# A change to a kernel

A Trainium2 kernel in Tile. Each change is traced through the code before it is run; then its result is given, and at the end why.

## The inputs

From the reference program:

~~~python
D_MODEL = 1024
BATCH = 1
SEQ = 128
DEPTH = 2
DEC_BATCH = 1
DEC_SEQ = 256
PAST_LEN = 128
GRID_W = 64
DN_HEADS = D_MODEL // 128
DN_DK = 128
DN_DV = 128
DN_CHUNK = 64
CONV_K = 3
SC_WIDTH = D_MODEL
ATT_HEADS = D_MODEL // 128
ATT_KV_HEADS = ATT_HEADS // 4
HEAD_DIM = 128
Q_BLOCK = 128
ROPE_THETA = 10000.0
MLP_HIDDEN = 4 * D_MODEL
N_BRANCH = 3
RMS_EPS = 1e-6
IN_SIZES = (DN_HEADS * DN_DK, DN_HEADS * DN_DK, DN_HEADS * DN_DV, DN_HEADS * DN_DV, 2 * DN_HEADS, 2 * DN_HEADS, SC_WIDTH, SC_WIDTH, SC_WIDTH, ATT_HEADS * HEAD_DIM, ATT_KV_HEADS * HEAD_DIM, ATT_KV_HEADS * HEAD_DIM, N_BRANCH * D_MODEL)
IN_TOTAL = sum(IN_SIZES)
kernel_name = "hybrid_flow_prefix_trunk_step"
~~~

The reference program's inputs, by name, type and shape:

~~~text
x_prompt: float32 [1, 128, 1024]
x_sample: float32 [1, 256, 1024]
cache_k: float32 [1, 2, 128, 2, 128]
cache_v: float32 [1, 2, 128, 2, 128]
state_dn: float32 [1, 2, 2, 8, 128, 128]
c: float32 [1, 1024]
c_ctx: float32 [1024]
w_mod: float32 [2, 1024, 6144]
b_mod: float32 [2, 6144]
g_pre_mix: float32 [2, 1024]
g_post_mix: float32 [2, 1024]
g_pre_mlp: float32 [2, 1024]
g_post_mlp: float32 [2, 1024]
w_in: float32 [2, 1024, 11808]
w_conv_dn: float32 [2, 3, 3072]
a_log: float32 [2, 2, 8]
dt_bias: float32 [2, 2, 8]
g_dn_out: float32 [2, 128]
w_conv_sc: float32 [2, 3, 1024]
g_q: float32 [2, 128]
g_k: float32 [2, 128]
w_br_dn: float32 [2, 1024, 1024]
w_br_sc: float32 [2, 1024, 1024]
w_br_att: float32 [2, 1024, 1024]
w_out: float32 [2, 1024, 1024]
w_mlp_up: float32 [2, 1024, 4096]
w_mlp_down: float32 [2, 4096, 1024]
~~~

## The kernel

This version passes the check below. Parts that the changes do not touch are left out, as marked.

~~~python
from contextlib import ExitStack
import numpy as np
import concourse.bass as bass
import concourse.tile as tile
from concourse import mybir
F32 = mybir.dt.float32
F32R = mybir.dt.float32r
AF = mybir.ActivationFunctionType
ALU = mybir.AluOpType
AX = mybir.AxisListType
ADD, SUB, MUL = ALU.add, ALU.subtract, ALU.mult
P = 128
L = 2
H = 8
T = 384
EPS = 1e-6
STREAMS = ((0, 128), (128, 384))
CW = 1088
W_DK, W_DQ, W_DV, W_SB, W_SCG, W_SX, W_MG = 0, 8, 16, 24, 32, 40, 48
W_BRDN, W_BRSC, W_BRATT, W_OUT, W_UP, W_DOWN = 72, 80, 88, 96, 104, 136
NW = 168
SHARE = 4
def build(tc, aps):
    nc = tc.nc
    PE, ACT, DVE, POOL, SP = nc.tensor, nc.scalar, nc.vector, nc.gpsimd, nc.sync
    top = ExitStack()
    const = top.enter_context(tc.tile_pool(name="const", bufs=1))
    wp = top.enter_context(tc.tile_pool(name="wp", bufs=3))
    hp = top.enter_context(tc.tile_pool(name="hp", bufs=1))
    tr = top.enter_context(tc.tile_pool(name="tr", bufs=8))
    sm = top.enter_context(tc.tile_pool(name="sm", bufs=1))
# ... lines 32 to 34 left out
    def trt(name="tr"):
        return tr.tile([P, T], F32, tag="tr", name=name)
    def mmtile():
        return pmm.tile([P, 512], F32, tag="mm", name="mm")
    def axtile():
        return pax.tile([P, 512], F32, tag="ax", name="ax")
    ident = const.tile([P, P], F32, name="ident")
    ones = const.tile([P, P], F32, name="ones")
    utri = const.tile([P, P], F32, name="utri")
    ltri = const.tile([P, P], F32, name="ltri")
    sel = const.tile([P, 3, 3], F32, name="sel")
# ... lines 46 to 52 stand in the diff
    gn = const.tile([P, L, 4, 8], F32, name="gn")
    mod = const.tile([P, L, 6, 2, 8], F32, name="mod")
    gpre = const.tile([P, L, 2, 2, 8], F32, name="gpre")
    gpost = const.tile([P, L, 2, 2, 8], F32, name="gpost")
    cdn = const.tile([P, L, 24, 3], F32, name="cdn")
    csc = const.tile([P, L, 8, 3], F32, name="csc")
    gdn = const.tile([P, L], F32, name="gdn")
    gqc = const.tile([P, L], F32, name="gqc")
    alog = const.tile([P, L, 16], F32, name="alog")
# ... lines 62 to 64 left out
    xt = [hp.tile([P, T], F32, tag=f"xt{k}", name=f"xt{k}") for k in range(8)]
    ot = [hp.tile([P, T], F32, tag=f"ot{k}", name=f"ot{k}") for k in range(8)]
    a_hi = [hp.tile([P, T], F32R, tag=f"ah{k}", name=f"ah{k}") for k in range(8)]
# ... lines 68 to 117 stand in the diff
            DVE.tensor_scalar(out=dg[:, t * P:(t + 1) * P], in0=ident, scalar1=y[:, t:t + 1], scalar2=None, op0=MUL)
        rb = axtile()
        for t in range(3):
            PE.matmul(rb[:, t * P:(t + 1) * P], lhsT=ones, rhs=dg[:, t * P:(t + 1) * P], start=True, stop=True)
# ... lines 122 to 128 stand in the diff
            wh, wl = hi[:, k * P:(k + 1) * P], lo[:, k * P:(k + 1) * P]
            PE.matmul(ps[:, :T], lhsT=wh, rhs=ah, start=first and k == 0, stop=False)
            PE.matmul(ps[:, :T], lhsT=wh, rhs=al, start=False, stop=False)
            PE.matmul(ps[:, :T], lhsT=wl, rhs=ah, start=False, stop=last and k == 7)
            if k in (2, 5):
                slot()
    hacts = list(zip(h_hi, h_lo))
    items = []
    threads = []
    done = set()
# ... lines 139 to 152 stand in the diff
        def run(_):
            while any(n not in done for n in names):
                slot()
        items.append(((), run))
    def DRAIN():
# ... lines 158 to 172 stand in the diff
        def half(kh):
# ... lines 174 to 181 stand in the diff
                        ah = h_hi[kk][:, t * P:(t + 1) * P]
                        al = h_lo[kk][:, t * P:(t + 1) * P]
                        wh, wl = hi[:, k * n:(k + 1) * n], lo[:, k * n:(k + 1) * n]
# ... lines 185 to 193 stand in the diff
    def setup():
        SP.dma_start(csil[:, :, 0:2], aps["cond"])
        for t_, n_ in ((sel, "sel"), (ident, "ident"), (bmod, "bmod"), (gn, "gn")):
            SP.dma_start(t_, aps[n_])
        POOL.memset(csil[:, :, 2:32], 0.0)
# ... lines 199 to 206 stand in the diff
        DVE.tensor_scalar(out=csil[:, :, 0:2], in0=th, scalar1=0.5, scalar2=None, op0=MUL)
    def late_consts():
        for t_, n_ in ((utri, "utri"), (ltri, "ltri"), (delta, "delta"), (rc, "rc"), (rs, "rs"), (cdn, "cdn"),
                       (csc, "csc"), (gdn, "gdn"), (gqc, "gqc")):
# ... lines 211 to 217 stand in the diff
                raw = ch[0]
                if k == 0:
                    st["ps"] = axtile()
                for j in range(4):
                    PE.matmul(st["ps"][32 * j:32 * j + 32, :256], lhsT=csil[:, k, :],
# ... lines 223 to 236 stand in the diff
                DVE.tensor_tensor(out=mod[:, l, piece, c, :].rearrange("p (j b) -> p j b", b=2),
                                  in0=v[:, c], in1=bm, op=ADD)
                i, kind = divmod(piece, 3)
                if kind == 1:
                    DVE.scalar_tensor_tensor(out=gpre[:, l, i, c, :], in0=mod[:, l, piece, c, :], scalar=1.0,
                                             in1=gn[:, l, 2 * i, :], op0=ADD, op1=MUL)
                elif kind == 2:
                    DVE.tensor_tensor(out=gpost[:, l, i, c, :], in0=mod[:, l, piece, c, :],
                                      in1=gn[:, l, 2 * i + 1, :], op=MUL)
        return [([("m", l, piece, k)], run_k(k)) for k in range(8)]
    def make_h(l, i, ps):
        rb = bcast_rsqrt(ps)
        for k in range(8):
            t = trt("ht")
            DVE.tensor_tensor(out=t, in0=rb[:, :T], in1=xt[k], op=MUL)
            for c, (a, b) in enumerate(STREAMS):
                DVE.tensor_scalar(out=t[:, a:b], in0=t[:, a:b], scalar1=gpre[:, l, i, c, k:k + 1],
                                  scalar2=mod[:, l, 3 * i, c, k:k + 1], op0=MUL, op1=ADD)
# ... lines 255 to 266 stand in the diff
        for k in range(8):
            DVE.tensor_tensor(out=ot[k], in0=rb[:, :T], in1=ot[k], op=MUL)
            (DVE if k % 2 else POOL).tensor_tensor(out=xt[k], in0=xt[k], in1=ot[k], op=ADD)
# ... lines 270 to 272 left out
    def layer(l):
        st = {}
# ... lines 275 to 284 left out
                xd = S["xdram"] = dram.tile([P, 8, T], F32, name="xd")
# ... lines 286 to 288 left out
        def open_mixer():
            es = st["es"] = ExitStack()
            mk = lambda n, b=1: es.enter_context(tc.tile_pool(name=n + str(l), bufs=b))
            st["kq"] = mk("kq", 2)
            at = st["at"] = mk("at")
# ... lines 294 to 296 left out
            st["V"] = at.tile([P, 4, 2, P], F32, name="V")
            st["cq"] = at.tile([P, 2, P], F32, name="cq")
            st["sq"] = at.tile([P, 2, P], F32, name="sq")
# ... lines 300 to 307 left out
            POOL.tensor_tensor(out=st["sq"], in0=rs, in1=gq, op=MUL)
            st["bt"] = sm.tile([P, 2, 8, 3], F32, tag="bt", name="bt")
            st["z"] = sm.tile([P, 2, 8, 3], F32, tag="z", name="z")
# ... lines 311 to 387 stand in the diff
            eg = st["egc"] = C("egc")
            ACT.activation(out=eg, in_=gc, func=AF.Exp)
# ... lines 390 to 404 stand in the diff
                DVE.scalar_tensor_tensor(out=dst[:, a:b - 1], in0=src[:, a + 1:b], scalar=w[:, 2:3],
                                         in1=dst[:, a:b - 1], op0=MUL, op1=ADD)
        def evac_qkv(h, which):
# ... lines 408 to 422 stand in the diff
                for t in range(3):
                    PE.transpose(pt[:, t * P:(t + 1) * P], d[:, t * P:(t + 1) * P], ident)
                yield
# ... lines 426 to 433 stand in the diff
                if which > 0:
                    tok = kq.tile([P, 3, P], F32, tag="Kt" if which == 1 else "Vt", name="tok")
                    ACT.copy(tok.rearrange("p t d -> p (t d)"), pt[:, :T])
                    st[("", "Kt", "Vt")[which], h] = tok
# ... lines 438 to 456 stand in the diff
            KT, QT, ssk = st["KT", h], st["QT", h], st["ssk", h]
            gc, egc, bt = sel3(st["gc"], h), sel3(st["egc"], h), st["bt"][:, :, h, :]
            E = W("E", [2, 3, P], 2)
# ... lines 460 to 466 stand in the diff
            bc = lambda v: v.unsqueeze(1).to_broadcast([P, 2, 3])
            DVE.scalar_tensor_tensor(out=cM, in0=bt, scalar=-0.5, in1=bc(rk2), op0=MUL, op1=MUL)
            DVE.scalar_tensor_tensor(out=cV, in0=bt, scalar=0.25, in1=bc(rk), op0=MUL, op1=MUL)
            DVE.tensor_tensor(out=cS, in0=cM, in1=egc, op=MUL)
            yield
            yield
            for d in range(2):
                for t in range(3):
# ... lines 475 to 480 stand in the diff
            pg, pq = axtile(), axtile()
            for t in range(3):
                s = slice(t * P, (t + 1) * P)
# ... lines 484 to 488 left out
            M = W("M", [2, 3, P])
# ... lines 490 to 498 left out
            Mc, Pr, MB = (W(n, [2, 3, 32]) for n in ("Mc", "Pr", "MB"))
            Xc = W("Xc", [2, 3, 32], 2)
            Mr = W("Mr", [3, 32])
            for q in range(4):
                s = slice(32 * q, 32 * q + 32)
                POOL.tensor_copy(Mr[s, :, ::-1], M[s, 1, :, s])
# ... lines 505 to 513 stand in the diff
                POOL.memset(M[s, 0, :, 32 * q:], 0.0)
                POOL.memset(M[s, 1, :, :32 * q + 32], 0.0)
            for d in range(2):
# ... lines 517 to 524 stand in the diff
                DVE.tensor_reduce(out=f6(Xc)[:, :, i], in_=f6(Pr)[:, :, 0:i + 1], axis=AX.X, op=ADD)
                if i > 10 or i % 2 == 0:
                    yield
            st["dn", h] = (E, cS, cV, M, Xc)
        def delta_b(h):
            dn = st["dn"]
            W = lambda n, s, b=1: dn.tile([P] + s, F32, tag=n, name=n, bufs=b)
            E, cS, cV, M, Xc = st["dn", h]
            KT, QT, Kt, Vt, ssq = (st[n, h] for n in ("KT", "QT", "Kt", "Vt", "ssq"))
# ... lines 534 to 543 left out
            first, prompt, second = ((0, 1), (1, 2)), ((0, 0), (1, 0)), ((0, 2), (1, 1))
# ... lines 545 to 577 left out
            def solve(ps_):
# ... lines 579 to 587 left out
                for it in range(3):
# ... lines 589 to 595 left out
                    src = Y
# ... lines 597 to 606 left out
            S1 = W("S1", [2, P])
            for j, (d, t) in enumerate(first):
                DVE.scalar_tensor_tensor(out=S1[:, d, :], in0=S0[:, d, :], scalar=egl[:, d, t:t + 1],
# ... lines 610 to 617 stand in the diff
                yield
            po = axtile()
            for t in range(3):
# ... lines 621 to 623 left out
                if t:
                    for d in range(2):
                        Sx = S0 if (d, t) in first else S1
                        PE.matmul(s, lhsT=Qe[:, d, t - 1, :], rhs=Sx[:, d, :], start=False, stop=d == 1)
# ... lines 628 to 642 stand in the diff
                s = slice(t * P, (t + 1) * P)
                DVE.scalar_tensor_tensor(out=od[:, s], in0=po[:, s], scalar=r[:, t:t + 1],
                                         in1=sg[:, t, (h % 2) * P:(h % 2 + 1) * P], op0=MUL, op1=MUL)
            yield
            yield
            pt = axtile()
            for t in range(3):
                PE.transpose(pt[:, t * P:(t + 1) * P], od[:, t * P:(t + 1) * P], ident)
            yield
# ... lines 652 to 678 stand in the diff
                for hh in range(2):
                    PE.transpose(ps2[:, hh * P:(hh + 1) * P], qv[:, hh, :], ident)
# ... lines 681 to 702 stand in the diff
                    spawn(attn_tile(h, t, box), ("att", l, h, t))
                    yield
                    yield
# ... lines 706 to 708 left out
        def attn_tile(h, t, box):
            at = st["at"]
            hh, kv = h % 2, h // 4
            sc = st["qsc", h // 2][:, t, hh:hh + 1]
# ... lines 713 to 735 left out
        def attn_pv(h, box):
            kv = h // 4
# ... lines 738 to 740 left out
            po = axtile()
# ... lines 742 to 748 left out
        def evac_sc(f, which):
            def run(ps):
                kq = st["kq"]
# ... lines 752 to 803 stand in the diff
            FM(l, W_SB + f, hacts, evac_sc(f, 2))
        def qgroup(g):
            TM("q", l, g, 256, evac_q(g))
# ... lines 807 to 815 left out
        used, fi = 0, 0
        for h in range(9):
# ... lines 818 to 829 left out
                JOIN(("db", l, h - 1))
            if h < 8:
                if h < 7:
# ... lines 833 to 868 stand in the diff
        def evac_up(k):
# ... lines 870 to 878 stand in the diff
            w = W_DOWN + 4 * m + 2 * hf
            box = {}
            def run(j):
                def go(ch):
                    if j == 0:
# ... lines 884 to 897 stand in the diff
            for k in range(16):
                FM(l, W_UP + 16 * hf + k, hacts, evac_up(k))
# ... lines 900 to 907 stand in the diff
                residual(False)
                for k in range(8):
                    SP.dma_start(aps["y"][:, k, :], xt[k])
# ... lines 911 to 925 stand in the diff
    c = {"ident": np.eye(P, dtype=np.float32)}
    c["utri"] = (i[:, None] <= i[None, :]).astype(np.float32)
    c["ltri"] = (i[:, None] >= i[None, :]).astype(np.float32)
# ... lines 929 to 932 left out
    delta = np.zeros((P, 2, 3, 32), np.float32)
# ... lines 934 to 972 left out
    dq, dk, dv, dg, db, da, sb, scg, sx, aq, ak, av, mg = np.split(
        w, np.cumsum([1024, 1024, 1024, 1024, 16, 16, 1024, 1024, 1024, 1024, 256, 256]), axis=2)
# ... lines 975 to 986 left out
def kernel(**inputs):
# ... lines 988 to 990 left out
    arrays = {f"in_{k}": v for k, v in layout(inputs).items()}
    aps = {k[3:]: nc.dram_tensor(k, v.shape, mybir.dt.from_np(v.dtype), kind="ExternalInput").ap()
           for k, v in arrays.items()}
# ... lines 994 to 1000 stand in the diff
    return (y[:P].reshape(1, P, 1024), y[P:].reshape(1, 256, 1024),
            r["out_nk"].reshape(1, L, P, 2, P), r["out_nv"].reshape(1, L, P, 2, P),
            np.ascontiguousarray(r["out_ns"].transpose(0, 3, 1, 2, 4)).reshape(1, L, 2, 8, P, P))
~~~

## The check

Each version is built for the chip and then run in the instruction-level simulator with its race detector on. The run must end, and the outputs must be finite and agree with the reference within bounds. A version can fail by a data race, a semaphore race, a deadlock, NaN or inf, wrong values, a read of memory that it has not written, or a refusal by the build. The simulator fills memory that was never written with NaN and refuses most reads of bytes that still belong to an earlier tile. Tile gives a tile its slot at its first write; tiles of one tag take their slots in the order in which the code first writes them, while other ready work may be reordered; a deadlock over slots is found when the kernel is built.

## Change 1, to the kernel above

~~~diff
--- before.py
+++ after.py
@@ -46,7 +46,8 @@
     delta = const.tile([P, 2, 3, 32], F32, name="delta")
     rc = const.tile([P, 2, P], F32, name="rc")
     rs = const.tile([P, 2, P], F32, name="rs")
-    mhalf = const.tile([P, 48], F32, name="mhalf")
+    mhalf = const.tile([P, 6], F32, name="mhalf")
+    junk = const.tile([P, P], F32, name="junk")
     xe = const.tile([P, 2, 3, P], F32, name="xe")
     csil = const.tile([P, 8, 32], F32, name="csil")
     bmod = const.tile([P, L, 6, 8], F32, name="bmod")
@@ -68,50 +69,90 @@
     a_lo = [hp.tile([P, T], F32R, tag=f"al{k}", name=f"al{k}") for k in range(8)]
     aacts = list(zip(a_hi, a_lo))
     S = {}
-    fetched = {}
-    def fetch(key):
+    order, raws, parts = [], {}, {}
+    pipe = {"cur": -1, "dma": 0, "hi": 0, "lo": 0, "free": 0}
+    RAW, AHEAD = 3, 2
+    def chunk_source(key):
         kind = key[0]
         if kind == "w":
-            src, n = aps["wf"][key[1], key[2]], 1024
-        elif kind == "q":
-            src, n = aps["wq"][key[1], key[2], key[3]], 1024
-        elif kind == "g":
-            src, n = aps["wdg"][key[1], key[2], key[3]], 1024
-        elif kind == "k":
-            src, n = aps["wkv"][key[1], key[2], key[3]], 1088
-        else:
-            src, n = aps["wmod"][key[1], key[2], key[3]], 1024
-        raw = wp.tile([P, CW], F32, tag="wr", name="wr")
-        SP.dma_start(raw[:, :n], src)
-        if kind == "m":
-            fetched[key] = raw
-            return
-        hi = wp.tile([P, CW], F32R, tag="wh", name="wh")
-        lo = wp.tile([P, CW], F32R, tag="wl", name="wl")
-        ACT.copy(hi[:, :n], raw[:, :n])
-        S["nw"] = S.get("nw", 0) + 1
-        eng = POOL if SHARE and S["nw"] % SHARE == 0 else DVE
-        eng.tensor_tensor(out=lo[:, :n], in0=raw[:, :n], in1=hi[:, :n].bitcast(F32), op=SUB)
-        fetched[key] = (hi, lo)
-    def rsqrt(src, n, tag):
-        y = sm.tile([P, n], F32, tag=tag + "y", name=tag + "y", bufs=2)
+            return aps["wf"][key[1], key[2]], 1024
+        name = {"q": "wq", "g": "wdg", "k": "wkv", "m": "wmod"}[kind]
+        return aps[name][key[1], key[2], key[3]], 1088 if kind == "k" else 1024
+    def pipe_load():
+        while pipe["dma"] < min(len(order), pipe["free"] + RAW):
+            c = pipe["dma"]
+            src, n = chunk_source(order[c])
+            raws[c] = wp.tile([P, CW], F32, tag="wr", name="wr")
+            SP.dma_start(raws[c][:, :n], src)
+            pipe["dma"] += 1
+    def pipe_split():
+        for stage in ("hi", "lo"):
+            while pipe[stage] < len(order) and order[pipe[stage]][0] == "m":
+                if stage == "lo" or pipe["hi"] == pipe["lo"]:
+                    pipe[stage] += 1
+                    if stage == "hi":
+                        pipe["lo"] += 1
+                else:
+                    break
+        if pipe["lo"] < pipe["hi"]:
+            c = pipe["lo"]
+            n = chunk_source(order[c])[1]
+            hi, lo = parts[c]
+            S["nw"] = S.get("nw", 0) + 1
+            eng = POOL if SHARE and S["nw"] % SHARE == 0 else DVE
+            eng.tensor_tensor(out=lo[:, :n], in0=raws.pop(c)[:, :n], in1=hi[:, :n].bitcast(F32), op=SUB)
+            pipe["lo"] += 1
+            pipe["free"] += 1
+            return True
+        if pipe["hi"] < min(pipe["dma"], pipe["cur"] + AHEAD + 1):
+            c = pipe["hi"]
+            n = chunk_source(order[c])[1]
+            parts[c] = (wp.tile([P, CW], F32R, tag="wh", name="wh"), wp.tile([P, CW], F32R, tag="wl", name="wl"))
+            ACT.copy(parts[c][0][:, :n], raws[c][:, :n])
+            pipe["hi"] += 1
+            return True
+        return False
+    def pipe_take(c):
+        pipe["cur"] = c
+        pipe_load()
+        if order[c][0] == "m":
+            pipe["free"] += 1
+            return raws.pop(c)
+        while pipe["lo"] <= c:
+            pipe_split()
+            pipe_load()
+        return parts.pop(c)
+    def newton(y, src, n, tag):
         t = sm.tile([P, n], F32, tag=tag + "t", name=tag + "t", bufs=2)
-        POOL.tensor_tensor(out=y, in0=src, in1=mhalf[:, :n], op=ALU.pow)
         DVE.tensor_tensor(out=t, in0=y, in1=y, op=MUL)
         DVE.tensor_tensor(out=t, in0=t, in1=src, op=MUL)
         DVE.tensor_scalar(out=t, in0=t, scalar1=-0.5, scalar2=1.5, op0=MUL, op1=ADD)
         DVE.tensor_tensor(out=y, in0=y, in1=t, op=MUL)
+    def rsqrt(src, n, tag):
+        y = sm.tile([P, n], F32, tag=tag + "y", name=tag + "y", bufs=3)
+        POOL.tensor_tensor(out=y, in0=src, in1=mhalf[:, :n], op=ALU.pow)
+        yield
+        newton(y, src, n, tag)
         return y
-    def stats(src, k, ps):
+    def rsqrt_now(src, n, tag):
+        y = sm.tile([P, n], F32, tag=tag + "y", name=tag + "y", bufs=3)
+        POOL.tensor_tensor(out=y, in0=src, in1=mhalf[:, :n], op=ALU.pow)
+        newton(y, src, n, tag)
+        return y
+    def square(src):
         sq = trt("sq")
         ACT.activation(out=sq, in_=src, func=AF.Square)
+        return sq
+    def stat_mm(sq, k, ps):
         for t in range(3):
             PE.matmul(ps[:, 0:3], lhsT=sq[:, t * P:(t + 1) * P], rhs=sel[:, t, :],
                       start=k == 0 and t == 0, stop=k == 7 and t == 2)
+    def stats(src, k, ps):
+        stat_mm(square(src), k, ps)
     def bcast_rsqrt(ps):
         ms = sm.tile([P, 3], F32, tag="n_ms", name="n_ms", bufs=2)
         DVE.tensor_scalar(out=ms, in0=ps[:, 0:3], scalar1=EPS, scalar2=None, op0=ADD)
-        y = rsqrt(ms, 3, "n_")
+        y = rsqrt_now(ms, 3, "n_")
         dg = trt("dg")
         ACT.mul(dg[:, 0:P], ident, y[:, 0:1])
         for t in (1, 2):
@@ -122,7 +163,7 @@
         return rb
     def split(k, src):
         ACT.copy(a_hi[k], src)
-        POOL.tensor_tensor(out=a_lo[k], in0=src, in1=a_hi[k].bitcast(F32), op=SUB)
+        (POOL, DVE)[k % 2].tensor_tensor(out=a_lo[k], in0=src, in1=a_hi[k].bitcast(F32), op=SUB)
     def fm_mm(ps, w, acts, first=True, last=True):
         hi, lo = w
         for k, (ah, al) in enumerate(acts):
@@ -139,14 +180,16 @@
     def X(fn, *a):
         items.append(((), lambda _: fn(*a)))
     def slot():
+        pipe_split()
+        pipe_load()
         for th in list(threads):
             try:
                 next(th[0])
             except StopIteration:
                 threads.remove(th)
                 done.add(th[1])
-    def spawn(gen, name=None):
-        threads.append((gen, name))
+    def spawn(gen, name=None, front=False):
+        threads.insert(0 if front else len(threads), (gen, name))
     def START(name, gen, *a):
         items.append(((), lambda _: spawn(gen(*a), name)))
     def JOIN(*names):
@@ -158,15 +201,16 @@
         def run(_):
             while threads:
                 slot()
+            pipe_load()
         items.append(((), run))
     def G(keys, fn):
         items.append((tuple(keys), fn))
     def FM(l, row, acts, evac):
         def run(ch):
             ps = mmtile()
-            fm_mm(ps, ch[0], acts)
-            evac(ps)
+            fm_mm(ps, ch[0], acts() if callable(acts) else acts)
             slot()
+            spawn(evac(ps), front=True)
         G([("w", l, row)], run)
     def TM(kind, l, g, n, evac):
         st = {}
@@ -174,8 +218,10 @@
             def run(ch):
                 hi, lo = ch[0]
                 if kh == 0:
-                    st["ps"] = [mmtile() for _ in range(3)]
+                    st["ps"] = []
                 for t in range(3):
+                    if kh == 0:
+                        st["ps"].append(mmtile())
                     ps = st["ps"][t]
                     for k in range(4):
                         kk = kh * 4 + k
@@ -185,9 +231,9 @@
                         PE.matmul(ps[:, :n], lhsT=ah, rhs=wh, start=kk == 0, stop=False)
                         PE.matmul(ps[:, :n], lhsT=ah, rhs=wl, start=False, stop=False)
                         PE.matmul(ps[:, :n], lhsT=al, rhs=wh, start=False, stop=kk == 7)
+                    slot()
                     if kh == 1:
-                        evac(t, ps)
-                    slot()
+                        spawn(evac(t, ps), front=True)
             return run
         G([(kind, l, g, 0)], half(0))
         G([(kind, l, g, 1)], half(1))
@@ -199,8 +245,8 @@
         POOL.memset(mhalf, -0.5)
         POOL.memset(ones, 1.0)
         POOL.memset(xe, 0.0)
-        th = const.tile([P, 8, 2], F32, name="cth")
-        cr = const.tile([P, 8, 2], F32, name="craw")
+        th = trt("cth")[:, 0:16].rearrange("p (k c) -> p k c", c=2)
+        cr = trt("craw")[:, 0:16].rearrange("p (k c) -> p k c", c=2)
         DVE.tensor_copy(cr, csil[:, :, 0:2])
         ACT.activation(out=th, in_=cr, func=AF.Tanh, scale=0.5)
         DVE.scalar_tensor_tensor(out=th, in0=th, scalar=1.0, in1=cr, op0=ADD, op1=MUL)
@@ -211,7 +257,7 @@
             SP.dma_start(t_, aps[n_])
         for t_, n_ in ((alog, "alog"), (dtb, "dtb")):
             SP.dma_start(t_, aps[n_].partition_broadcast(P))
-    def modpiece(l, piece):
+    def modpiece(l, piece, slots=True):
         st = {}
         def run_k(k):
             def run(ch):
@@ -223,14 +269,21 @@
                               rhs=raw[:, j * 256:(j + 1) * 256], start=k == 0, stop=k == 7,
                               tile_position=(0, 32 * j))
                 if k == 7:
-                    done()
+                    if slots:
+                        spawn(finish())
+                    else:
+                        for _ in finish():
+                            pass
             return run
-        def done():
+        def finish():
+            yield
             row = trt("modrow")
             ACT.copy(row[:, :256], st["ps"][:, :256])
+            yield
             ps = axtile()
             for b in range(2):
                 PE.transpose(ps[:, b * P:(b + 1) * P], row[:, b * P:(b + 1) * P], ident)
+            yield
             v = ps[:, 0:256].rearrange("p (b j c) -> p c j b", b=2, j=4)
             bm = bmod[:, l, piece, :].rearrange("p (j b) -> p j b", b=2)
             for c in range(2):
@@ -255,12 +308,14 @@
             ACT.copy(h_hi[k], t)
             POOL.tensor_tensor(out=h_lo[k], in0=t, in1=h_hi[k].bitcast(F32), op=SUB)
     def post_evac(l, i, f, src):
-        if f == 0:
-            S["ss"] = axtile()
-        stats(src, f, S["ss"])
+        sq = square(src)
         for c, (a, b) in enumerate(STREAMS):
             DVE.tensor_scalar(out=ot[f][:, a:b], in0=src[:, a:b], scalar1=gpost[:, l, i, c, f:f + 1],
                               scalar2=None, op0=MUL)
+        yield
+        if f == 0:
+            S["ss"] = axtile()
+        stat_mm(sq, f, S["ss"])
     def residual(want_stats):
         rb = bcast_rsqrt(S["ss"])
         ps = axtile() if want_stats else None
@@ -311,77 +366,85 @@
         def rope(dst, t1, u):
             d, a, b = (v.rearrange("p n (x h m) -> p n x h m", x=2, h=2) for v in (dst, t1, u))
             for hf in range(2):
-                for n in range(dst.shape[1]):
-                    DVE.tensor_tensor(out=d[:, n, :, hf], in0=a[:, n, :, hf], in1=b[:, n, :, 1 - hf], op=ADD)
+                DVE.tensor_tensor(out=d[:, :, :, hf], in0=a[:, :, :, hf], in1=b[:, :, :, 1 - hf], op=ADD)
+        pair = lambda v: v[:, :256].rearrange("p (n d) -> p n d", n=2)
         def evac_k(t, ps):
             at = st["at"]
-            ss = at.tile([P, 2], F32, tag="kss", name="kss", bufs=2)
+            ss = at.tile([P, 2], F32, tag="kss", name="kss", bufs=3)
             for kv in range(2):
-                junk = trt("junk")
-                ACT.activation(out=junk[:, :P], in_=ps[:, kv * P:(kv + 1) * P], func=AF.Square,
-                               accum_out=ss[:, kv:kv + 1])
+                ACT.activation(out=junk, in_=ps[:, kv * P:(kv + 1) * P], func=AF.Square, accum_out=ss[:, kv:kv + 1])
+            ACT.activation(out=st["bt"][:, :, :, t], in_=ps[:, 256:272].rearrange("p (d h) -> p d h", d=2),
+                           func=AF.Tanh, scale=0.5)
             DVE.tensor_scalar(out=ss, in0=ss, scalar1=1.0 / P, scalar2=EPS, op0=MUL, op1=ADD)
-            r = rsqrt(ss, 2, "k_")
+            r = yield from rsqrt(ss, 2, "k_")
             kn = trt("kn")
-            knv = kn[:, :256].rearrange("p (n d) -> p n d", n=2)
+            knv = pair(kn)
             for kv in range(2):
                 DVE.scalar_tensor_tensor(out=knv[:, kv], in0=ps[:, kv * P:(kv + 1) * P], scalar=r[:, kv:kv + 1],
                                          in1=st["gkb"], op0=MUL, op1=MUL)
-            ACT.activation(out=st["bt"][:, :, :, t], in_=ps[:, 256:272].rearrange("p (d h) -> p d h", d=2),
-                           func=AF.Tanh, scale=0.5)
+            yield
             if t == 0:
                 SP.dma_start(aps["nk"][l], knv)
-                src = knv
             else:
-                t1 = trt("kt1")
-                u = trt("ku")
-                t1v, uv = (v[:, :256].rearrange("p (n d) -> p n d", n=2) for v in (t1, u))
+                t1v, uv = pair(trt("kt1")), pair(trt("ku"))
                 POOL.tensor_tensor(out=t1v, in0=knv, in1=rc[:, t - 1:t, :].to_broadcast([P, 2, P]), op=MUL)
                 DVE.tensor_tensor(out=uv, in0=knv, in1=rs[:, t - 1:t, :].to_broadcast([P, 2, P]), op=MUL)
+                yield
                 rope(knv, t1v, uv)
-                src = knv
+                yield
             ps2 = axtile()
             for kv in range(2):
-                PE.transpose(ps2[:, kv * P:(kv + 1) * P], src[:, kv, :], ident)
-            p2 = ps2[:, :256].rearrange("p (n d) -> p n d", n=2)
+                PE.transpose(ps2[:, kv * P:(kv + 1) * P], knv[:, kv, :], ident)
+            yield
+            p2 = pair(ps2)
             if t == 0:
                 ACT.mul(st["KTp"], p2, gqc[:, l:l + 1])
             else:
                 ACT.copy(st["KTs"][:, :, t * P:(t + 1) * P], p2)
+            done.add(("KT", l, t))
         def evac_v(t, ps):
-            ACT.copy(st["V"][:, t], ps[:, :256].rearrange("p (n d) -> p n d", n=2))
+            ACT.copy(st["V"][:, t], pair(ps))
             DVE.tensor_tensor(out=st["z"][:, :, :, t], in0=ps[:, 256:272].rearrange("p (d h) -> p d h", d=2),
                               in1=dtb[:, l, :].rearrange("p (d h) -> p d h", d=2), op=ADD)
             if t == 0:
+                yield
                 SP.dma_start(aps["nv"][l], st["V"][:, 0])
+            elif t == 2:
+                yield
+                spawn(gates())
         def gates():
             C = lambda n: sm.tile([P, 48], F32, tag=n, name=n)
             z = st["z"].rearrange("p d h t -> p (d h t)")
             bt = st["bt"].rearrange("p d h t -> p (d h t)")
             DVE.tensor_scalar(out=bt, in0=bt, scalar1=1.0, scalar2=None, op0=ADD)
             e, s, w, a = C("ge"), C("gs"), C("gw"), C("ga")
+            ea = sm.tile([P, 16], F32, name="gea")
+            ACT.activation(out=ea, in_=alog[:, l, :], func=AF.Exp)
             ACT.activation(out=e, in_=z, func=AF.Abs)
             ACT.activation(out=e, in_=e, func=AF.Exp, scale=-1.0)
+            yield
             DVE.tensor_scalar(out=s, in0=e, scalar1=2.0, scalar2=None, op0=ADD)
             DVE.reciprocal(out=s, in_=s)
             DVE.tensor_tensor(out=s, in0=s, in1=e, op=MUL)
             DVE.tensor_tensor(out=w, in0=s, in1=s, op=MUL)
             DVE.tensor_scalar(out=a, in0=w, scalar1=1.0 / 17, scalar2=None, op0=MUL)
+            yield
             for c in (15, 13, 11, 9, 7, 5, 3):
                 DVE.scalar_tensor_tensor(out=a, in0=a, scalar=1.0 / c, in1=w, op0=ADD, op1=MUL)
+            yield
             DVE.scalar_tensor_tensor(out=a, in0=a, scalar=1.0, in1=s, op0=ADD, op1=MUL)
             DVE.tensor_scalar(out=w, in0=z, scalar1=0.0, scalar2=None, op0=ALU.max)
             DVE.scalar_tensor_tensor(out=a, in0=a, scalar=2.0, in1=w, op0=MUL, op1=ADD)
-            ea = sm.tile([P, 16], F32, name="gea")
-            ACT.activation(out=ea, in_=alog[:, l, :], func=AF.Exp)
             g = sm.tile([P, 16, 3], F32, name="gg")
             DVE.scalar_tensor_tensor(out=g, in0=a.rearrange("p (x t) -> p x t", t=3), scalar=-1.0,
                                      in1=ea.unsqueeze(2).to_broadcast([P, 16, 3]), op0=MUL, op1=MUL)
+            yield
             gf = g.rearrange("p x t -> p (x t)")
             ps = axtile()
             PE.matmul(ps[:, 0:24], lhsT=utri, rhs=gf[:, 0:24], start=True, stop=True)
             PE.matmul(ps[:, 24:48], lhsT=ltri, rhs=gf[:, 24:48], start=True, stop=True)
             PE.matmul(ps[:, 48:96], lhsT=ones, rhs=gf, start=True, stop=True)
+            yield
             gc, dl, gl = C("gc"), C("dl"), C("gl")
             DVE.tensor_copy(gc, ps[:, 0:48])
             DVE.tensor_tensor(out=dl, in0=ps[:, 48:96], in1=gc, op=SUB)
@@ -390,15 +453,19 @@
             ACT.activation(out=dl, in_=dl, func=AF.Exp)
             ACT.activation(out=gl, in_=ps[:, 48:96], func=AF.Exp)
             st["gc"], st["edl"], st["egl"] = gc, dl, gl
+            yield
             ps2 = axtile()
             PE.transpose(ps2[:48, :P], gc, ident)
+            yield
             row = trt("grow")
             ACT.copy(row[:48, :P], ps2[:48, :P])
             scr = dram.tile([48, P], F32, name="scr")
+            yield
             SP.dma_start(scr, row[:48, :P])
             st["scr"] = scr
-        def conv(src, w, dst, c0):
+        def conv(src, w, dst):
             ACT.mul(dst, src, w[:, 1:2])
+            yield
             for a, b in STREAMS:
                 DVE.scalar_tensor_tensor(out=dst[:, a + 1:b], in0=src[:, a:b - 1], scalar=w[:, 0:1],
                                          in1=dst[:, a + 1:b], op0=MUL, op1=ADD)
@@ -408,15 +475,13 @@
             def run(ps):
                 kq = st["kq"]
                 c = trt("c")
-                conv(ps[:, :T], cdn[:, l, 8 * which + h, :], c, 0)
+                yield from conv(ps[:, :T], cdn[:, l, 8 * which + h, :], c)
+                yield
                 th = trt("th")
                 ACT.activation(out=th, in_=c, func=AF.Tanh, scale=0.5)
+                yield
                 d = trt("vt") if which == 2 else kq.tile([P, T], F32, tag=("QT", "KT")[which], name="QK")
                 DVE.scalar_tensor_tensor(out=d, in0=th, scalar=1.0, in1=c, op0=ADD, op1=MUL)
-                spawn(rest(d))
-            def rest(d):
-                kq = st["kq"]
-                yield
                 yield
                 yield
                 pt = axtile()
@@ -426,8 +491,7 @@
                 if which < 2:
                     ss = kq.tile([P, 3], F32, tag="ssq" if which == 0 else "ssk", name="ss")
                     for t in range(3):
-                        junk = trt("junk")
-                        ACT.activation(out=junk[:, :P], in_=pt[:, t * P:(t + 1) * P], func=AF.Square,
+                        ACT.activation(out=junk, in_=pt[:, t * P:(t + 1) * P], func=AF.Square,
                                        accum_out=ss[:, t:t + 1])
                     st[("QT", "KT")[which], h] = d
                     st[("ssq", "ssk")[which], h] = ss
@@ -438,19 +502,21 @@
             return run
         def evac_dg(g):
             def run(t, ps):
-                kq = st["kq"]
                 if t == 0:
-                    st["sg", g] = kq.tile([P, 3, 256], F32, tag="sg", name="sg", bufs=1)
+                    st["sg_", g] = st["kq"].tile([P, 3, 256], F32, tag="sg", name="sg", bufs=1)
                 th = trt("gth")
                 ACT.activation(out=th[:, :256], in_=ps[:, :256], func=AF.Tanh, scale=0.5)
-                DVE.scalar_tensor_tensor(out=st["sg", g][:, t, :], in0=th[:, :256], scalar=1.0, in1=ps[:, :256],
+                yield
+                DVE.scalar_tensor_tensor(out=st["sg_", g][:, t, :], in0=th[:, :256], scalar=1.0, in1=ps[:, :256],
                                          op0=ADD, op1=MUL)
+                if t == 2:
+                    st["sg", g] = st["sg_", g]
             return run
         sel3 = lambda v, h: v.rearrange("p (d h t) -> p d h t", d=2, h=8)[:, :, h, :]
         def rows(h):
             return st["scr"].rearrange("(d h t) f -> d h t f", d=2, h=8)[:, h]
         def delta_a(h):
-            while any((n, h) not in st for n in ("KT", "QT", "Vt")):
+            while "scr" not in st or any((n, h) not in st for n in ("KT", "QT", "Vt")):
                 yield
             dn = st["dn"]
             W = lambda n, s, b=1: dn.tile([P] + s, F32, tag=n, name=n, bufs=b)
@@ -460,7 +526,7 @@
             SP.dma_start(E.rearrange("p d t f -> p d (t f)"), rows(h).rearrange("d t f -> d (t f)").partition_broadcast(P))
             kk = W("kk", [3], 2)
             DVE.tensor_scalar(out=kk, in0=ssk, scalar1=4 * EPS, scalar2=None, op0=ADD)
-            rk = rsqrt(kk, 3, "rk_")
+            rk = yield from rsqrt(kk, 3, "rk_")
             rk2 = W("rk2", [3], 2)
             DVE.reciprocal(out=rk2, in_=kk)
             cM, cS, cV = W("cM", [2, 3], 2), W("cS", [2, 3], 2), W("cV", [2, 3], 2)
@@ -475,6 +541,7 @@
                     ACT.activation(out=E[:, d, t, :], in_=E[:, d, t, :], func=AF.Abs, bias=gc[:, d, t:t + 1],
                                    scale=-1.0)
             ACT.activation(out=E, in_=E, func=AF.Exp, scale=-1.0)
+            yield
             yield
             while h and ("nt", l, h - 1) not in done:
                 yield
@@ -505,9 +572,8 @@
             for q in range(4):
                 s = slice(32 * q, 32 * q + 32)
                 POOL.tensor_copy(Mc[s, 0], M[s, 0, :, s])
-            DVE.stream_shuffle(out=Mc[:, 1], in_=Mr, mask=list(range(31, -1, -1)))
             POOL.tensor_copy(Pr, delta)
-            DVE.tensor_copy(Xc[:, :, :, 0], delta[:, :, :, 0])
+            yield
             yield
             for q in range(4):
                 s = slice(32 * q, 32 * q + 32)
@@ -517,8 +583,10 @@
                 sg = 1 if d == 0 else -1
                 POOL.affine_select(out=E[:, d], in_=E[:, d], compare_op=ALU.is_ge, fill=0.0, base=0,
                                    pattern=[[0, 3], [sg, P]], channel_multiplier=-sg)
-            yield
+            DVE.stream_shuffle(out=Mc[:, 1], in_=Mr, mask=list(range(31, -1, -1)))
+            DVE.tensor_copy(Xc[:, :, :, 0], delta[:, :, :, 0])
             f6 = lambda v: v.rearrange("p d t c -> p (d t) c")
+            yield
             for i in range(1, 32):
                 DVE.stream_shuffle(out=f6(MB)[:, :, 0:i], in_=f6(Mc)[:, :, 0:i], mask=[i] * 32)
                 DVE.tensor_tensor(out=f6(Pr)[:, :, 0:i], in0=f6(MB)[:, :, 0:i], in1=f6(Xc)[:, :, 0:i], op=MUL)
@@ -610,8 +678,8 @@
                                          in1=pS[:, j * P:(j + 1) * P], op0=MUL, op1=ADD)
             so = trt("so")
             ACT.copy(so[:, :2 * P], pS[:, 2 * P:4 * P])
+            yield
             SP.dma_start(aps["ns"][l, h].rearrange("p d f -> p (d f)"), so[:, :2 * P])
-            yield
             yield from kstate(second, S1)
             yield from solve(second)
             while ("sg", h // 2) not in st:
@@ -628,15 +696,12 @@
             yield
             ro = W("ro", [3], 2)
             for t in range(3):
-                junk = trt("junk")
-                ACT.activation(out=junk[:, :P], in_=po[:, t * P:(t + 1) * P], func=AF.Square,
-                               accum_out=ro[:, t:t + 1])
+                ACT.activation(out=junk, in_=po[:, t * P:(t + 1) * P], func=AF.Square, accum_out=ro[:, t:t + 1])
             eq = W("eq", [3], 2)
             DVE.tensor_scalar(out=eq, in0=ssq, scalar1=EPS * P, scalar2=4 * EPS * EPS * P, op0=MUL, op1=ADD)
             yield
             DVE.scalar_tensor_tensor(out=ro, in0=ro, scalar=1.0 / P, in1=eq, op0=MUL, op1=ADD)
-            r = rsqrt(ro, 3, "ro_")
-            yield
+            r = yield from rsqrt(ro, 3, "ro_")
             od = trt("od")
             sg = st["sg", h // 2]
             for t in range(3):
@@ -652,27 +717,20 @@
             DVE.tensor_scalar(out=ot[h], in0=pt[:, :T], scalar1=gdn[:, l:l + 1], scalar2=0.5, op0=MUL, op1=MUL)
         def evac_q(g):
             def run(t, ps):
-                at = st["at"]
                 if t == 0:
-                    st["qss", g] = at.tile([P, 3, 2], F32, tag="qss", name="qss", bufs=2)
+                    st["qss", g] = st["at"].tile([P, 3, 2], F32, tag="qss", name="qss", bufs=4)
                 ss = st["qss", g]
                 for hh in range(2):
-                    junk = trt("junk")
-                    ACT.activation(out=junk[:, :P], in_=ps[:, hh * P:(hh + 1) * P], func=AF.Square,
+                    ACT.activation(out=junk, in_=ps[:, hh * P:(hh + 1) * P], func=AF.Square,
                                    accum_out=ss[:, t, hh:hh + 1])
-                q = trt("q")
-                qv = q[:, :256].rearrange("p (n d) -> p n d", n=2)
-                pv = ps[:, :256].rearrange("p (n d) -> p n d", n=2)
+                qv, pv = pair(trt("q")), pair(ps)
                 if t == 0:
                     ACT.copy(qv, pv)
                 else:
-                    u = trt("qu")
-                    uv = u[:, :256].rearrange("p (n d) -> p n d", n=2)
+                    uv = pair(trt("qu"))
                     DVE.tensor_tensor(out=qv, in0=pv, in1=st["cq"][:, t - 1:t, :].to_broadcast([P, 2, P]), op=MUL)
                     DVE.tensor_tensor(out=uv, in0=pv, in1=st["sq"][:, t - 1:t, :].to_broadcast([P, 2, P]), op=MUL)
                     rope(qv, qv, uv)
-                spawn(rest(t, qv))
-            def rest(t, qv):
                 yield
                 yield
                 ps2 = axtile()
@@ -681,22 +739,25 @@
                 yield
                 for hh in range(2):
                     ACT.copy(ot[2 * g + hh][:, t * P:(t + 1) * P], ps2[:, hh * P:(hh + 1) * P])
-                if t == 2:
-                    attn_scale(g)
+                if t < 2:
+                    return
+                at = st["at"]
+                ms = at.tile([P, 6], F32, tag="qms", name="qms", bufs=2)
+                DVE.tensor_scalar(out=ms, in0=ss.rearrange("p t n -> p (t n)"), scalar1=1.0 / P, scalar2=EPS,
+                                  op0=MUL, op1=ADD)
+                r = yield from rsqrt(ms, 6, "q_")
+                sc = at.tile([P, 3, 2], F32, tag="qsc", name="qsc", bufs=4)
+                DVE.tensor_scalar(out=sc.rearrange("p t n -> p (t n)"), in0=r, scalar1=P ** -0.5, scalar2=None,
+                                  op0=MUL)
+                st["qsc", g] = sc
             return run
-        def attn_scale(g):
-            at = st["at"]
-            ss = st["qss", g].rearrange("p t n -> p (t n)")
-            ms = at.tile([P, 6], F32, tag="qms", name="qms", bufs=2)
-            DVE.tensor_scalar(out=ms, in0=ss, scalar1=1.0 / P, scalar2=EPS, op0=MUL, op1=ADD)
-            r = rsqrt(ms, 6, "q_")
-            sc = at.tile([P, 3, 2], F32, tag="qsc", name="qsc", bufs=2)
-            DVE.tensor_scalar(out=sc.rearrange("p t n -> p (t n)"), in0=r, scalar1=P ** -0.5, scalar2=None, op0=MUL)
-            st["qsc", g] = sc
         def attn():
+            while any(("KT", l, t) not in done for t in range(3)):
+                yield
             for h in range(8):
                 while ("qsc", h // 2) not in st:
                     yield
+                yield
                 box = {"PT": st["at"].tile([P, 3, 256], F32, tag="PT", name="PT", bufs=2),
                        "PT0": st["at"].tile([P, P], F32, tag="PT0", name="PT0", bufs=2)}
                 for t in range(3):
@@ -752,52 +813,63 @@
                 if which == 0:
                     c = st["scx"] = kq.tile([P, T], F32, tag="scx", name="scx", bufs=1)
                     ACT.copy(c, ps[:, :T])
+                    yield
                 elif which == 1:
                     p = trt("scp")
                     DVE.tensor_tensor(out=p, in0=ps[:, :T], in1=st["scx"], op=MUL)
+                    yield
                     c = st["scc"] = kq.tile([P, T], F32, tag="scc", name="scc", bufs=1)
-                    conv(p, csc[:, l, f, :], c, 0)
+                    yield from conv(p, csc[:, l, f, :], c)
                 else:
                     y = trt("scy")
                     DVE.tensor_tensor(out=y, in0=ps[:, :T], in1=st["scc"], op=MUL)
-                    split(f, y)
+                    yield
+                    ACT.copy(a_hi[f], y)
+                    yield
+                    POOL.tensor_tensor(out=a_lo[f], in0=y, in1=a_hi[f].bitcast(F32), op=SUB)
             return run
         def evac_mg(f, keep=False):
             def run(ps):
-                kq = st["kq"]
-                th = st["gth", f] = xt[f] if keep else kq.tile([P, T], F32, tag="mg", name="mgth", bufs=2)
+                th = st["gth", f] = xt[f] if keep else trt("mgth")
                 ACT.activation(out=th, in_=ps[:, :T], func=AF.Tanh, scale=0.5)
+                yield
             return run
-        def evac_y(f, first):
+        def evac_y(f, first, last=False):
             def run(ps):
                 th, mix = st["gth", f], xt[f]
                 if first:
                     DVE.scalar_tensor_tensor(out=mix, in0=th, scalar=1.0, in1=ps[:, :T], op0=ADD, op1=MUL)
-                else:
-                    DVE.scalar_tensor_tensor(out=th, in0=th, scalar=1.0, in1=ps[:, :T], op0=ADD, op1=MUL)
-                    POOL.tensor_tensor(out=mix, in0=mix, in1=th, op=ADD)
+                    return
+                DVE.scalar_tensor_tensor(out=th, in0=th, scalar=1.0, in1=ps[:, :T], op0=ADD, op1=MUL)
+                yield
+                POOL.tensor_tensor(out=mix, in0=mix, in1=th, op=ADD)
+                if last:
+                    yield
+                    hi, lo = st["m"][f]
+                    ACT.mul(hi, mix, 0.5)
+                    yield
+                    DVE.scalar_tensor_tensor(out=lo, in0=mix, scalar=0.5, in1=hi.bitcast(F32), op0=MUL, op1=SUB)
+                    yield
+                    SP.dma_start(xt[f], S["xdram"][:, f, :])
             return run
-        def split_mix(f):
-            DVE.tensor_scalar(out=xt[f], in0=xt[f], scalar1=0.5, scalar2=None, op0=MUL)
-            split(f, xt[f])
+        st_m = lambda: st["m"]
         if l == 0:
             X(setup)
             X(pre0)
-            items.extend(modpiece(0, 1) + modpiece(0, 0))
+            items.extend(modpiece(0, 1, False) + modpiece(0, 0, False))
             X(late_consts)
         X(pre_h)
         X(open_mixer)
         TM("k", l, 0, 272, evac_k)
         TM("k", l, 1, 272, evac_v)
-        X(gates)
         def qkv(h):
             FM(l, W_DK + h, hacts, evac_qkv(h, 1))
             FM(l, W_DQ + h, hacts, evac_qkv(h, 0))
             FM(l, W_DV + h, hacts, evac_qkv(h, 2))
-        def merge(f, wrow, br, first):
+        def merge(f, wrow, br, first, last=False):
             if not first:
                 FM(l, W_MG + 8 * br + f, hacts, evac_mg(f))
-            FM(l, wrow + f, aacts, evac_y(f, first))
+            FM(l, wrow + f, aacts, evac_y(f, first, last))
         def scf(f):
             FM(l, W_SCG + f, hacts, evac_sc(f, 0))
             FM(l, W_SX + f, hacts, evac_sc(f, 1))
@@ -833,36 +905,31 @@
                     used += 3
                     qkv(h + 1)
                 JOIN(("da", l, h))
+        def close_dn():
+            st["es"].close()
+            es = st["es"] = ExitStack()
+            mp = es.enter_context(tc.tile_pool(name=f"mlp{l}", bufs=1))
+            st["m"] = [(mp.tile([P, T], F32R, tag=f"uh{k}", name=f"uh{k}"),
+                        mp.tile([P, T], F32R, tag=f"ul{k}", name=f"ul{k}")) for k in range(8)]
+            st["u"] = list(aacts) + st["m"]
         DRAIN()
-        spread = modpiece(l, 2) + modpiece(l, 3) + modpiece(l, 4)
+        X(close_dn)
         for f in range(8):
             X(lambda f=f: split(f, ot[f]))
-        m2 = list(spread)
+        m2 = modpiece(l, 2) + modpiece(l, 3) + modpiece(l, 4)
         def more(n):
             for _ in range(min(n, len(m2))):
                 items.append(m2.pop(0))
         for f in range(8):
-            merge(f, W_BRDN, 0, False)
+            merge(f, W_BRDN, 0, False, True)
             more(2)
         for f in range(8):
-            X(split_mix, f)
-        def reload_x():
-            for k in range(8):
-                SP.dma_start(xt[k], S["xdram"][:, k, :])
-        X(reload_x)
-        for f in range(8):
-            FM(l, W_OUT + f, aacts, lambda ps, f=f: post_evac(l, 0, f, ps[:, :T]))
+            FM(l, W_OUT + f, st_m, lambda ps, f=f: post_evac(l, 0, f, ps[:, :T]))
             more(1)
-        def open_mlp():
-            st["es"].close()
-            es = st["es2"] = ExitStack()
-            mp = es.enter_context(tc.tile_pool(name=f"mlp{l}", bufs=1))
-            st["u"] = list(aacts) + [(mp.tile([P, T], F32R, tag=f"uh{k}", name=f"uh{k}"),
-                                      mp.tile([P, T], F32R, tag=f"ul{k}", name=f"ul{k}")) for k in range(8)]
+        DRAIN()
         def mid():
             make_h(l, 1, residual(True))
         X(mid)
-        X(open_mlp)
         m2 = modpiece(l, 5)
         if l + 1 < L:
             m2 += modpiece(l + 1, 1) + modpiece(l + 1, 0)
@@ -870,9 +937,12 @@
             def run(ps):
                 r, u = trt("relu"), trt("u2")
                 ACT.activation(out=r, in_=ps[:, :T], func=AF.Relu)
+                yield
                 DVE.tensor_tensor(out=u, in0=ps[:, :T], in1=r, op=MUL)
+                yield
                 hi, lo = st["u"][k]
                 ACT.copy(hi, u)
+                yield
                 POOL.tensor_tensor(out=lo, in0=u, in1=hi.bitcast(F32), op=SUB)
             return run
         def down(m, hf):
@@ -884,14 +954,17 @@
                         box["ps"] = mmtile()
                     ps = box["ps"]
                     fm_mm(ps, ch[0], st["u"][8 * j:8 * j + 8], j == 0, j == 1)
+                    slot()
                     if j == 1:
-                        if hf == 0:
-                            ACT.copy(ot[m], ps[:, :T])
-                        else:
-                            DVE.tensor_tensor(out=ot[m], in0=ps[:, :T], in1=ot[m], op=ADD)
-                            post_evac(l, 1, m, ot[m])
-                    slot()
+                        spawn(evac(ps), front=True)
                 return go
+            def evac(ps):
+                if hf == 0:
+                    ACT.copy(ot[m], ps[:, :T])
+                    return
+                DVE.tensor_tensor(out=ot[m], in0=ps[:, :T], in1=ot[m], op=ADD)
+                yield
+                yield from post_evac(l, 1, m, ot[m])
             for j in range(2):
                 G([("w", l, w + j)], run(j))
         for hf in range(2):
@@ -900,8 +973,9 @@
                 more(1)
             for m in range(8):
                 down(m, hf)
+        DRAIN()
         def end():
-            st["es2"].close()
+            st["es"].close()
             if l + 1 < L:
                 S["pre"] = residual(True)
             else:
@@ -911,15 +985,11 @@
         X(end)
     for l in range(L):
         layer(l)
-    order = [key for keys, _ in items for key in keys]
-    nxt = used = 0
-    ahead = 2
+    order.extend(key for keys, _ in items for key in keys)
+    c = 0
     for keys, fn in items:
-        used += len(keys)
-        while nxt < min(len(order), used + ahead):
-            fetch(order[nxt])
-            nxt += 1
-        fn([fetched.pop(k) for k in keys])
+        fn([pipe_take(c + i) for i in range(len(keys))])
+        c += len(keys)
     top.close()
 def constants():
     i = np.arange(P)
@@ -994,7 +1064,7 @@
     for k, s in OUTS.items():
         aps[k] = nc.dram_tensor(f"out_{k}", s, F32, kind="ExternalOutput").ap()
     with tile.TileContext(nc) as tc:
-        with tc.manual_schedule(engines={mybir.EngineType.PE}):
+        with tc.manual_schedule():
             build(tc, aps)
     r = run_bass_kernel_spmd(nc, [arrays], core_ids=[0]).results[0]
     y = r["out_y"].transpose(2, 1, 0).reshape(T, 1024)
~~~

### Trace

1. The hunks, in order.
- Constants: `mhalf` shrinks from 48 to 6 columns; `junk` [P,P] is new in `const`.
- `fetch` becomes `pipe_load`, `pipe_split` and `pipe_take` over tags `wr`, `wh`, `wl` (3 slots each).
- `rsqrt` becomes a generator, with `rsqrt_now` beside it; `stats` is divided into `square` and `stat_mm`; `split` alternates POOL and DVE.
- `slot` also runs the pipe; `spawn` gains `front`.
- `FM` and `down` spawn their evacuation after their last `slot()`, and `TM` that of tile t after the slot of pass t, instead of calling it.
- `setup` takes `cth` and `craw` from tag `tr`; `modpiece` spawns `finish`; `post_evac` becomes a generator.
- `evac_k`, `evac_v`, `gates`, `conv`, `evac_qkv`, `evac_dg`, `delta_a`, `delta_b`, `evac_q`, `attn`, `evac_sc`, `evac_mg` and `evac_y` gain yields.
- `close_dn` opens the `mlp` pool early with `uh0..7` and `ul0..7`, named `st["m"]`. `split_mix` and `reload_x` go; their work moves into `evac_y(..., last)`. `W_OUT` now reads `st_m`.
- The main loop uses `pipe_take`; `manual_schedule()` loses its PE restriction.

2. `mhalf`: can a request exceed 6 columns? The callers pass n = 3 (`n_`, `rk_`, `ro_`), 2 (`k_`) and 6 (`q_`). `in1=mhalf[:, :n]` fits, and `POOL.memset(mhalf, -0.5)` covers all of it. `junk` is only ever an ACT output of 128 columns. Closed.

3. Weight pipe, `wr`. Loads satisfy `dma < free + 3`. At start, chunks 0, 1 and 2 load. The first items are modulation chunks: `pipe_take(0)` raises `free` to 1 and returns the tile; the matmuls are emitted next, and chunk 3 loads at `pipe_take(1)`. That places the old readers ahead of the new writer in the code. For a "w" chunk, `free` rises after the `lo` subtraction, the last reader of the raw tile. At most 3 raw tiles are outstanding.

4. Can an "m" chunk between two "w" chunks stall the pipe? With w at c, m at c+1 and w at c+2, both pointers skip c+1 once `hi == lo`, so c+2 is split early and frees one count before c+1 does. The outstanding count is still `dma - free`, at most 3. Whether chunk c+4 takes c+2's slot or waits for c+1's, the reader of c+1 needs only a load already issued. In the last trip `len(order)` bounds every loop.

5. `wh` and `wl`: `hi < cur + AHEAD + 1` lets cur, cur+1 and cur+2 exist. Chunk cur+2 replaces cur-1, whose matmuls were emitted before `pipe["cur"] = c`. Three slots suffice.

6. Evacuation against `mm` slots. In `TM`, tile t's evacuation is spawned after the slot of pass t. For `evac_k` at t=2, the next `TM` gives step 1 at its t=0 slot and step 2, the last read of `ps`, at its t=1 slot, before its third `mm` tile. The pool's `bufs` stand in lines left out, so this closes only if there are at least three.

7. The spawned form raises one question everywhere: are all writes of a tile emitted before the matmuls that read it? An `FM` supplies three slots: inside `fm_mm` after k=2, after k=5, and one after k=7. The new evacuation is spawned after that third slot, so its first step waits for the next item that calls `slot()`.

8. MLP up to down. `evac_up(15)` needs four steps: relu, product, `ACT.copy(hi, u)`, `lo`. After it, `down(0)` with j=0 reads `st["u"][0:8]` and supplies three slots, so `hi` is emitted there. With j=1 it reads elements 8 to 15; the slot after k=2 emits `lo` before the k=7 matmuls. This handover closes.

9. Shortcut branch. `evac_sc(f, 2)` needs three steps: y, `a_hi`, `a_lo`. `scx` and `scc` close: the conv of which=1 finishes in the third slot of the which=2 `FM`, before that evacuation is spawned. What stands between the last `scf` and the first shortcut merge lies in lines left out; no finding rests on it.

10. Merge to `W_OUT`. `evac_y` with `last` has five steps:
- step 1: `th = (th+1)*ps`;
- step 2: `POOL.tensor_tensor(out=mix...)`;
- step 3: `ACT.mul(hi, mix, 0.5)`, the first write of `uh{f}`;
- step 4: `lo`, the first write of `ul{f}`;
- step 5: the reload of `xt[f]`.
For f=0, the next merge has two `FM`s with six slots, so all five steps run. For f=6, the two `FM`s of merge 7 do the same.

11. For f=7: `FM(W_BRDN + 7)` runs its last slot and then spawns `evac_y(7)`. Next comes `more(2)`: two `modpiece` items. Their `run` emits four matmuls and perhaps `spawn(finish())`; neither it nor `pipe_take` calls `slot()`, only `pipe_split` and `pipe_load`. No step of `evac_y(7)` happens there.

12. Next is `FM(l, W_OUT + 0, st_m, ...)`. Is there a `DRAIN()` or `JOIN` between? The hunk prints these lines contiguously: the merge loop, then the `W_OUT` loop, with `DRAIN()` only after the latter. `fm_mm` then goes k=0,1,2, slot (step 1); k=3,4,5, slot (step 2, the mix addition); then k=6 and k=7. At k=7, `lhsT=wh, rhs=ah` reads `uh7`, and the next matmul reads `ul7`.

13. Could an earlier write have filled those bytes? `close_dn` makes `uh7` and `ul7` fresh in the new `mlp` pool, and no line writes them before `evac_y(7)`. `ACT.mul(hi, mix, 0.5)` is step 3, run only in the slot after k=7. The removed path had `X(split_mix, f)` for every f before `W_OUT`, and that was the ordering. Dependencies follow code order, so the later write is ordered after this read, not before it. On PE the emitted order is fixed in any case. `W_OUT + 0` therefore contracts two operands that have no writer.

14. The remaining places. In `setup`, `craw` is written before `cth`; it closes. `gates` is spawned in `evac_v(2)`, after all of `bt` and `z`; it closes. `delta_a` now waits for `scr`. `evac_mg` leaves `kq` for `tr`, which suits the closed pool. `sg` has one slot and its rewrite order under full manual scheduling depends on lines left out, so a cycle there is possible but not shown.

15. Weighing. The certain fault is the read of `uh7` and `ul7` by `W_OUT + 0` in layer 0, on every schedule, since step 3 of `evac_y(7)` follows it in the code. A tile with no earlier write should surface as a read of unwritten memory; NaN in the outputs, or a build stop because the tile has no slot yet, are the less likely faces of the same fault. A slot cycle from full manual order ranks below it. The forecast is a failure by reading memory never written.

Verdict before the run: it reads memory that it has not written, or goes out of bounds (chance of passing: 4 in 100).

### Result

The version read memory that it had not written, or went out of bounds.

~~~text
RuntimeError: Attempt to read data for sbuf tensor uh7_7551 (id: 988) accessed memory that's potentially conflicting with
  - KTs_419 (line 351, 
~~~

## Trying a fix

Steps 11 to 13 found this fault: `uh7_7551` (id 988) is the unwritten `uh7` that `W_OUT + 0` reads. `KTs_419` (line 351, then cut) previously held those bytes. The repair can finish `evac_y(7)` before `W_OUT`; one `DRAIN()` also covers `ul7`.

~~~diff
--- before.py
+++ after.py
@@ -924,4 +924,5 @@
             merge(f, W_BRDN, 0, False, True)
             more(2)
+        DRAIN()
         for f in range(8):
             FM(l, W_OUT + f, st_m, lambda ps, f=f: post_evac(l, 0, f, ps[:, :T]))
~~~

The drain emits all five steps of `evac_y(7)` and any pending `finish`, so both halves have writers before `W_OUT + 0`. None of these threads waits for a later item, and the pipe's bound still follows `cur`, so the drain ends without new tiles in flight beyond that bound. The main risk is a second fault hidden behind this read, in the MLP, in layer 1 or in ordering that rests on left-out lines. Chance of passing: 77 in 100.

The patched version passed the check.

The run confirms that the patched version passes this check; it was not run on a chip. `DRAIN()` cures the fault: all five steps of `evac_y(7)`, both writes of the operands included, are emitted before `W_OUT + 0`. It also puts the just spawned `finish` of `modpiece(l, 3)`, with its two transposes, ahead of that item, which gives up their interleaving with it. No printed place shows the same slip.

## Why change 1 failed

The deciding rule is how Tile records dependencies: they follow code order, so no wait puts a read after a write emitted later. Before the change, `X(split_mix, f)` for every f stood ahead of `W_OUT`, and its writes were emitted at once, not in steps. The order is wrong in the program itself, so a chip would contract whatever bytes earlier tiles left there (not run).

The trace in hindsight. The trace's forecast was right. Steps 10 to 13 decided it, and they hold. Recounted and standing: three slots per `FM`, four steps in `evac_up(15)` with `lo` emitted before k=7 of the second half, and `mhalf` requests of 2, 3 and 6.

Step 1 says that `delta_b` gains yields, which is false: one moves ahead of the `ns` DMA and one moves into `rsqrt`, and their number stays the same. Nothing in the finding rests on it.

Step 15 left NaN and a build stop open; the message settles it as a refused read of bytes that earlier belonged to another tile. Step 6 rested on the unprinted `bufs` of the `mm` pool, and steps 9 and 14 on left-out lines. The patched version keeps the one-slot `sg` lines of step 14 and passes, so that possible cycle did not arise.

To carry over. When an evacuation becomes a generator spawned after its producer, count for the last producer the scheduler slots before its first consumer's read, and compare that with the steps up to the write. Check the loop boundary, where the next item reads the last element, not only the middle trips.
